# A change to a kernel

A Trainium2 kernel in raw Bass. Each change is traced through the code before it is run; then its result is given, and at the end why.

## The inputs

From the reference program:

~~~python
D_MODEL = 1024
BATCH = 1
SEQ = 512
DEPTH = 2
DEC_BATCH = 8
DEC_SEQ = 1
PAST_LEN = 1024
PAGE_SIZE = 128
N_A = DEPTH // 2
HEAD_DIM = 64
MIX_WIDTH = D_MODEL
MEM_HEADS = 4
MEM_WIDTH = MEM_HEADS * HEAD_DIM
SEQ_WIDTH = MIX_WIDTH - MEM_WIDTH
SSM_GROUP = 16
SSM_GROUPS = SEQ_WIDTH // SSM_GROUP
SSM_STATE = 64
FOX_HEADS = SEQ_WIDTH // HEAD_DIM
N_MEM = 256
D_FF = (11 * D_MODEL) // 4
CONV_W = 3
Q_BLOCK = 128
EPS = 1e-6
NEG_INF = -1e30
EIG_CLIP = -1e-4
ATTN_SCALE = HEAD_DIM ** -0.5
kernel_name = 's5_fox_yoco_decoder_step'
F32 = jnp.float32
~~~

The reference program's inputs, by name, type and shape:

~~~text
x_prompt: float32 [1, 512, 1024]
x_sample: float32 [8, 1, 1024]
state_ssm_re: float32 [1, 8, 48, 64]
state_ssm_im: float32 [1, 8, 48, 64]
cache_k: float32 [80, 128, 12, 64]
cache_v: float32 [80, 128, 12, 64]
cache_logf: float32 [80, 128, 12]
cache_mem_k: float32 [2, 8, 256, 4, 64]
cache_mem_v: float32 [2, 8, 256, 4, 64]
state_ffn_conv: float32 [2, 8, 2, 5632]
page_table: int32 [8, 8]
mem_prompt: float32 [1, 256, 1024]
w_in: float32 [2, 1024, 1024]
w_out: float32 [2, 1024, 1024]
norm_mix_pre: float32 [2, 1024]
norm_mix_post: float32 [2, 1024]
norm_ffn_pre: float32 [2, 1024]
norm_ffn_post: float32 [2, 1024]
mem_norm: float32 [2, 1024]
w_mem_kv: float32 [2, 1024, 512]
lam_re: float32 [1, 48, 64]
lam_im: float32 [1, 48, 64]
log_dt: float32 [1, 48]
b_re: float32 [1, 48, 64, 16]
b_im: float32 [1, 48, 64, 16]
c_re: float32 [1, 48, 16, 64]
c_im: float32 [1, 48, 16, 64]
d_skip: float32 [1, 768]
w_glu: float32 [1, 768, 768]
b_glu: float32 [1, 768]
kv_norm: float32 [1024]
w_kv: float32 [1024, 1548]
b_f: float32 [12]
w_up: float32 [2, 1024, 5632]
conv_w: float32 [2, 3, 5632]
conv_b: float32 [2, 5632]
w_down: float32 [2, 2816, 1024]
~~~

## The kernel

This version passes the check below. Parts that the changes do not touch are left out, as marked.

~~~python
import math
from contextlib import ExitStack
import numpy as np
import concourse.bass as bass
from concourse import mybir
F32 = mybir.dt.float32
F32R = mybir.dt.float32r
BF16 = mybir.dt.bfloat16
I32 = mybir.dt.int32
ALU = mybir.AluOpType
ACT = mybir.ActivationFunctionType
AX = mybir.AxisListType
P = 128
T = 512
NB = 8
NT = T + NB
HALF = ((0, 264), (264, NT))
D = 1024
KD = D // P
DFF = 2816
KF = DFF // P
KH = KF // 2
SEQW = 768
KS = SEQW // P
HEADS = 12
MEMH = 4
DH = 64
NMEM = 256
PAST = 1024
PAGE = 128
PAGES = PAST // PAGE
# ... lines 32 to 39 left out
NEG = -1e30
SCALE = DH ** -0.5
# ... lines 42 to 44 left out
class Own:
    def __init__(self, eng, step):
        self.eng, self.step, self.n, self.last = eng, step, 0, None
    def do(self, ins):
        self.n += 1
        ins.then_inc(self.step, 1)
        self.last = (self.step, self.n)
    def tell(self, ins, sem, value):
        ins.then_inc(sem, 1)
        self.last = (sem, value)
    def mark(self, sem):
        self.sync()
        self.eng.sem_inc(sem, 1)
    def sync(self):
        self.eng.wait_ge(*self.last)
# ... lines 60 to 74 left out
def misc_jobs():
    jobs = [("lam",), ("rows",), ("xsT",)] + [("xT", k) for k in range(KD)] + [("ms", "x0", 0), ("ms", "x0", 1)]
# ... lines 77 to 128 left out
AREAS = range(4, 10)
KV_PAGE, QB_PAGE = 10, 11
EXTRA = range(12, 16)
# ... lines 132 to 161 stand in the diff
    return min(6 + b, STEPS[0] - 1)
def stat_cols(units):
# ... lines 164 to 187 stand in the diff
    PH, PANELS = phases()
    J, FJ = misc_jobs(), fox_jobs()
    ctx = ExitStack()
    with ctx:
        def sb(name, shape, dt=F32):
            return ctx.enter_context(nc.sbuf_tensor(name, shape, dt))
        ident = sb("ident", [P, P])
        ones = sb("ones", [P, P])
# ... lines 196 to 204 left out
        newconv_at = nc.sbuf_base
        newconv = sb("newconv", [P, 2 * KF, 2 + NB])
        stats_at = nc.sbuf_base
        rstd = sb("rstd", [P, NT])
# ... lines 209 to 225 left out
        qrow = sb("qrow", [P, D])
# ... lines 227 to 248 left out
        free = split.at
        early = top - 5824
# ... lines 251 to 294 left out
        mem_x.append(dict(hi=b("mem_hi1", [P, KD, NMEM], F32R), lo=b("mem_lo1", [P, KD, NMEM], F32R)))
# ... lines 296 to 312 left out
        mb = [dict(v=a("mv0", [P, NB, 2, NMEM]), prod=a("mprod0", [P, 2, NMEM]), s_flat=a("ms0", [P, 2 * NB * MEMH + 32]),
# ... lines 314 to 332 left out
        lf = nc.alloc_sbuf_tensor_at("lf", [HEADS, 3, NT], F32, offset=kh_at + 4 * T * LF_HEAD)
# ... lines 334 to 336 left out
        qb = [a("qb0", [P, SEQW])]
# ... lines 338 to 347 left out
        heads.append(dict(prob=[a(f"prob{s}", [P, T]) for s in range(2)],
                          probT=[a(f"probT{s}", [P, T]) for s in range(2)],
                          onorm=nc.alloc_sbuf_tensor_at("onorm", [P, 4, 2, DH], F32, offset=logf_at)))
# ... lines 351 to 356 left out
        mb1.update(prod=mba("mprod1", [P, 2, NMEM]), s_flat=mba("ms1", [P, 2 * NB * MEMH + 32]),
                   dst=mba("mdst1", [P, 8, NB * MEMH]), mask=a("mem_mask1", [P, NMEM]))
        mb1["vm"] = mb1["prod"][:]
        mb.append(mb1)
        for m_ in mb:
            m_["s"] = m_["s_flat"][:, 0:2 * NB * MEMH].rearrange("p (b c h) -> p b c h", c=2, h=MEMH)
        areas = nc.alloc_sbuf_tensor_at("areas", [P, 6, KH * P], F32, offset=weights_at)
        spare = nc.alloc_sbuf_tensor_at("spare", [P, SEQW], F32, offset=(convw_at + 4 * 4 * 2 * KF + 31) // 32 * 32)
        page = [areas[:, 2 * n:2 * n + 2, KD * P:KH * P] for n in range(3)]
        page += [t.rearrange("p (a d) -> p a d", a=2) for t in (
# ... lines 367 to 378 stand in the diff
        big = [ctx.enter_context(nc.psum_tensor(f"big{n}", [P, 512], F32)) for n in range(4)]
# ... lines 380 to 389 left out
        def s_(name):
            if name not in S:
                S[name] = sem(name)
            return S[name]
# ... lines 394 to 405 left out
        def pv_bank(b):
            return fox[4] if b < PV_BESIDE else big[2 + (b - PV_BESIDE) % 2]
        def bank(job):
            return place(job)[0]
        def full(eng, job):
            _, made, _, before = place(job)
            eng.wait_ge(made, before + 1)
        def freed(own, ins, job):
            _, _, free_, before = place(job)
            own.tell(ins, free_, before + 1)
# ... lines 416 to 421 left out
        def _(sp):
# ... lines 423 to 428 left out
            def weights(name, src, after=None, start=0, stop=None):
                kb, n, base, _ = PH[name]
# ... lines 431 to 493 left out
            sp.wait_ge(s_("z_ready"), KS)
# ... lines 495 to 505 left out
            sp.wait_ge(s_("z_out"), 16 * KS)
# ... lines 507 to 586 left out
            def ffn_weights(l):
# ... lines 588 to 590 left out
                for f in range(2):
# ... lines 592 to 595 left out
                    kb, n, base, _ = PH[f"up{l}{f}"]
# ... lines 597 to 615 left out
            def page_load(n):
                before = page_before(n)
                if before is None and page_buffer(n) == QB_PAGE:
                    sp.wait_ge(s_("k_used"), NB * PAGES)
                elif before is None and page_buffer(n) in EXTRA:
                    sp.wait_ge(s_("s_done"), BANK0[1] + FIRST[1][FOX_PAIRS])
                elif before is not None and before < NB * PAGES:
                    sp.wait_ge(s_("k_used"), before + 1)
                elif before is not None:
                    sp.wait_ge(s_("v_used"), before - NB * PAGES + 1)
# ... lines 626 to 634 left out
            def beside_kv(i):
                store_k(i)
                if i == 5:
                    sp.wait_ge(s_("c_ready"), 1)
                    sp.wait_ge(s_("heads_set"), 1)
                    load(kh[DH:DH + 1, :, :], lf[:, 0, 0:T], "aug_in")
                if i == 7:
# ... lines 642 to 648 stand in the diff
            weights("win1", cols(I["w_in"][1]), beside_win1)
            wf = I["w_kv"].rearrange("(k p) n -> p k n", p=P)
            weights("kvf", lambda i: wf[:, :, 2 * SEQW:2 * SEQW + HEADS])
            weights("kv", cols(I["w_kv"]), beside_kv)
# ... lines 653 to 660 stand in the diff
            store(O["sample_k"].rearrange("b t h d -> (b t) (h d)"), kvs[0:NB, 0, :])
            store(O["sample_v"].rearrange("b t h d -> (b t) (h d)"), kvs[0:NB, 1, :])
# ... lines 663 to 673 stand in the diff
                for c in range(5):
# ... lines 675 to 682 left out
        def _(pool):
# ... lines 684 to 700 left out
            def lo(q, slot, kb):
                pool.wait_ge(hi_made, q + 1)
                pool.tensor_tensor(w_lo[slot][:, 0:kb, :], raw[slot][:, 0:kb, :],
                                   w_hi[slot][:, 0:kb, :].bitcast(F32), ALU.subtract).then_inc(lo_made, 1)
# ... lines 705 to 763 left out
            def s5_beside():
# ... lines 765 to 808 left out
                kb, _, base, _ = PH["glu"]
# ... lines 810 to 812 left out
            def k_products(first, stop):
                for n in range(first, stop):
                    b = n // PAGES
                    if n % PAGES == 0:
                        pool.wait_ge(s_("qb_ready"), b + 1)
                    pool.wait_ge(s_(page_in(n)[0]), page_in(n)[1])
                    p = page[page_buffer(n)]
# ... lines 820 to 826 stand in the diff
                    mask = block_diag[32 * q:32 * q + HEADS, :].rearrange("p (h d) -> p h d", d=DH)
                    own.do(pool.affine_select(out=mask, in_=mask, compare_op=ALU.not_equal, fill=1.0,
                                              base=-(HEADS // 2) * (q // 2),
# ... lines 830 to 836 stand in the diff
                    pool.wait_ge(lo_made, PH["win1"][2] + i + 1)
# ... lines 838 to 847 left out
            for name, (kb, n, base, _) in PH.items():
                if name == "win1":
# ... lines 850 to 853 left out
                        head_zeros(i)
# ... lines 855 to 864 stand in the diff
                    s5_beside()
# ... lines 866 to 868 left out
                first = 2 if name in ("glu", "up00", "up10") or n <= 2 else 0
# ... lines 870 to 876 left out
        def _(dve):
# ... lines 878 to 881 left out
            def evac(job, dst, src):
                full(dve, job)
                freed(own, V.tensor_copy(dst, src), job)
# ... lines 885 to 893 left out
            def lo(q):
                kb, slot = KD, q % 2
                dve.wait_ge(hi_made, q + 1)
                V.tensor_tensor(w_lo[slot][:, 0:kb, :], raw[slot][:, 0:kb, :],
                                w_hi[slot][:, 0:kb, :].bitcast(F32), ALU.subtract).then_inc(lo_made, 1)
            nstd = [0]
            def reciprocal_halves(name):
                nstd[0] += 1
                for n, (c0, c1) in enumerate(HALF):
                    _, _, rooted, before = place(("ms", name, n))
# ... lines 904 to 910 left out
            def reciprocal_mem():
                nstd[0] += 1
                _, _, rooted, before = place(("ms_mem",))
# ... lines 914 to 934 left out
            def tt(o, a_, b_, op):
                do(V.tensor_tensor(o, a_, b_, op))
                sync()
            def ts(o, a_, c0, c1, o0, o1):
                do(V.tensor_scalar(o, a_, c0, c1, o0, o1))
                sync()
# ... lines 941 to 1065 left out
            def mem_masked(l, m):
                dve.wait_ge(s_("blocks_set"), 2 * l + 1)
                full(dve, ("mpv", l))
                freed(own, V.tensor_tensor(m["vm"], bank(("mpv", l))[:].rearrange("p (h d) -> p h d", h=2),
                                           m["mask"][:].unsqueeze(1).to_broadcast([P, 2, NMEM]), ALU.mult),
                      ("mpv", l))
                sync()
                mark(s_("vmm_ready"))
            def mem_out(l, m):
                full(dve, ("mfin", l))
                pv = bank(("mfin", l))[:, 0:2 * 2 * 4].rearrange("p (h f g) -> p f h g", f=2, g=4)
                hi_, lo_ = (t_[:, 6:8, T:NT].rearrange("p f (h g) -> p f h g", g=4) for t_ in (x_hi, x_lo))
                do(V.tensor_copy(hi_, pv))
                sync()
# ... lines 1080 to 1116 stand in the diff
                p, units = BANKS[l][n]
                neg = ast[:, p % 2, 1, :]
                dve.wait_ge(s_("s_done"), BANK0[l] + n + 1)
                for i, (e, qi, c, w) in enumerate(units):
# ... lines 1121 to 1126 left out
            def head_norm(l, p):
                dve.wait_ge(s_("o_summed"), BANK0[l] + LAST[l][p] + 1)
                total, inv, onorm = ast[:, p % 2, 2, :], ast[:, p % 2, 3, :], heads[l]["onorm"]
# ... lines 1130 to 1298 left out
                    tell(V.tensor_tensor(o, srcv, h, ALU.subtract), s_("xlo_made"), stat[1] - 1 + c)
# ... lines 1300 to 1312 left out
            def post_norm(name, l, stat_name, nxt, nl):
# ... lines 1314 to 1316 left out
                for k in range(KD + 2):
# ... lines 1318 to 1320 left out
                    if 1 <= k <= KD:
                        dve.wait_ge(s_("y_scaled"), done + k)
# ... lines 1323 to 1354 left out
            def ffn(l):
                for f in range(2):
# ... lines 1357 to 1365 left out
                    with dve.Fori(0, KH) as it:
# ... lines 1367 to 1372 left out
                        for half in range(2):
# ... lines 1374 to 1382 left out
                            dve.wait_ge(s_("tap_made"), it * 2 + (2 * done + half + 1))
# ... lines 1384 to 1391 left out
                        dve.wait_ge(s_("silu_made"), it + (done + 1))
                        dve.wait_ge(s_("conv_made"), it * 2 + (2 * done + 2))
# ... lines 1394 to 1397 left out
                        V.tensor_tensor(h_lo[:, bass.ds(it, 1), :].rearrange("p a t -> p (a t)"), hf[:],
                                        h_hi[:, bass.ds(it, 1), :].rearrange("p a t -> p (a t)").bitcast(F32),
                                        ALU.subtract).then_inc(s_("h_made"), 1)
# ... lines 1401 to 1419 left out
            BH = NB * HEADS
            def past_sums():
                dve.wait_ge(s_("logf_in"), 16 * NB * PAGES)
                do(V.memset(pre[:, :, 0, :], 0.0))
# ... lines 1424 to 1435 stand in the diff
                    src = bank(("dc", a_))[:, 0:384].rearrange("p (b g h) -> p b g h", b=4, h=HEADS)
                    freed(own, V.tensor_tensor(pre[:, bs], cq[:, bs].unsqueeze(2).to_broadcast([P, 4, PAGES, HEADS]),
# ... lines 1438 to 1445 stand in the diff
                                       ALU.add))
# ... lines 1447 to 1460 stand in the diff
            for m in range(8):
# ... lines 1462 to 1479 left out
                elif m == 5:
                    sync()
                    mark(s_("q1_ready"))
                elif m == 6:
                    evac(("qrow", 1, 0), qrow[0:NB, 0:512], bank(("qrow", 1, 0))[0:NB, :])
# ... lines 1485 to 1494 stand in the diff
            do(V.tensor_tensor(z_[:, 0:264], big[2 * (q % 2)][0:HEADS, 0:264], rstd[0:HEADS, 0:264], ALU.mult))
            tell(V.tensor_tensor(z_[:, 264:NT], big[2 * (q % 2) + 1][0:HEADS, 0:256], rstd[0:HEADS, 264:NT], ALU.mult),
                 panel_read, q + 1)
# ... lines 1498 to 1519 stand in the diff
                    dve.wait_ge(s_(f"ktok_out{m % 2}"), 16 * (m // 2))
                if m < 6:
                    evac(("kvtok", m), ktok[m % 2][:], bank(("kvtok", m))[:].rearrange("p (c f) -> p c f", c=4))
                else:
                    evac(("kvtok", m), vtok[:, :, 2 * (m - 6):2 * (m - 5), 0:DH],
# ... lines 1525 to 1528 left out
                if m == LOGF_AT:
# ... lines 1530 to 1535 left out
                    idb = ident[0:NB, 0:NB].unsqueeze(2).to_broadcast([NB, NB, HEADS])
# ... lines 1537 to 1543 left out
            for m in range(12):
# ... lines 1545 to 1548 left out
                        dve.wait_ge(s_("kh_made"), m)
# ... lines 1550 to 1555 stand in the diff
            kv_out(11)
            k_scores(K_EARLY)
# ... lines 1558 to 1568 left out
                freed(own, V.tensor_tensor(lo_, o, hi_.bitcast(F32), ALU.subtract), ("fpv", b))
            row_max(1, 0)
            row_max(1, 1)
            for n in range(STEPS[1]):
                if n + 2 < NBANKS[1]:
                    row_max(1, n + 2)
                for p in LAST[1]:
                    if n == LAST[1][p] + 1:
                        head_norm(1, p)
# ... lines 1578 to 1614 stand in the diff
            pv_out(PV_BESIDE + 1)
            mem_out(1, m1)
            for b in range(PV_BESIDE + 2, NB):
# ... lines 1618 to 1627 left out
        def _(act):
# ... lines 1629 to 1749 left out
            for i in range(8):
# ... lines 1751 to 1754 left out
                if i >= 2:
                    mem_turned(i - 2)
                    if i == 2:
                        act.wait_ge(s_("z_out"), 16 * KS)
# ... lines 1759 to 1791 left out
            def decode_exp(s, n):
                act.wait_ge(s_("dexp_in"), n)
                tell(A.activation(s, s, ACT.Exp), s_("dexp"), n)
# ... lines 1795 to 1905 left out
            def ffn(l):
                for f in range(2):
                    base = PH[f"up{l}{f}"][2]
                    done = 22 * l + 11 * f
                    def work(it, half):
# ... lines 1911 to 1915 left out
                        act.wait_ge(s_("h_made"), it + (done + 1))
# ... lines 1917 to 1920 left out
                        if half == 1:
                            act.wait_ge(s_("conv_made"), it * 2 + (2 * done + 1))
# ... lines 1923 to 1955 left out
            kb, n, base, _ = PH["kv"]
            hi(KD, base + 1)
            act.wait_ge(s_("nabs_ready"), 1)
# ... lines 1959 to 1968 left out
            act.wait_ge(s_("k_used"), K_EARLY)
# ... lines 1970 to 1973 left out
            soft(1, 0)
# ... lines 1975 to 1982 stand in the diff
                    if Q_STEP[b] == n:
                        copy_query(b)
# ... lines 1985 to 1991 stand in the diff
            for a_ in range(2):
                for c in range(5):
                    n = P if c < 4 else NB
                    full(act, ("yT", c, a_))
                    freed(own, A.activation(ytok[c][0:n, 512 * a_:512 * a_ + 512], bank(("yT", c, a_))[0:n, :], ACT.Copy),
# ... lines 1997 to 1999 left out
        def _(pe):
# ... lines 2001 to 2017 left out
            def all_read(frees, jobs):
                for n, free_ in enumerate(frees):
                    pe.wait_ge(free_, (jobs - n + len(frees) - 1) // len(frees))
            def product(q, slot, kb, rhs, cols, wait_k=None, free=True, each=None):
# ... lines 2022 to 2037 left out
            def phase(name, rhs=xs_, cols=HALF, wait_k=None, each=None):
                kb, n, base, _ = PH[name]
# ... lines 2040 to 2051 left out
            def x_split(k):
                pe.wait_ge(s_("xlo_made"), nsplit[0] + k + 1)
# ... lines 2054 to 2066 left out
            def x_stats(name):
                done, o = nx[0], []
                nx[0] += KD
                def add(k):
                    if k == 0:
                        o.extend(take(("ms", name, n)) for n in range(2))
                    pe.wait_ge(s_("xsq_made"), done + k + 1)
# ... lines 2074 to 2238 left out
            def decode_turn(jT, st, BH, n):
                pe.wait_ge(s_("dmax1"), n)
                give(turn(take(jT)[0:BH, 0:P], st[:, 0, 0:BH], P), jT)
            def decode_max(jM, st, BH, n):
                pe.wait_ge(s_("dmax2"), n)
                give(pe.matmul(take(jM)[:, 0:BH], ones[0:BH, :], st[0:BH, 2, 0:BH], start=True, stop=True), jM)
            def decode_total(jD, st, BH, n):
                pe.wait_ge(s_("dsum"), n)
                give(pe.matmul(take(jD)[:, 0:BH], ones[:], st[:, 3, 0:BH], start=True, stop=True), jD)
            def q_rows(l, a_, ks):
                job = ("qrow", l, a_)
                o = take(job)
                for n, k in enumerate(ks):
                    src = y[:, k, T:NT] if (k >= 6 or l == 0) else qs[:, k, :]
                    c = n * P if l else (k - 4) * P
                    ins = turn(o[0:NB, c:c + P], src, P)
                give(ins, job)
            def mem_query(l, b):
# ... lines 2257 to 2263 stand in the diff
                    for c in range(2):
                        for g in range(4):
                            b = 4 * half + g
                            at = (2 * b + c) * MEMH
# ... lines 2268 to 2271 left out
            def mem_gather(l, m):
                pe.wait_ge(s_("vmm_ready"), l + 1)
                o = take(("mfin", l))
                for half in range(2):
                    for f in range(2):
                        at = (2 * half + f) * 4
# ... lines 2278 to 2332 left out
            for n in range(STEPS[0]):
# ... lines 2334 to 2346 left out
                for b in range(NB):
                    if mem_step(b) == n:
                        if b == 0:
                            pe.wait_ge(s_("qrow_ready"), 1)
# ... lines 2351 to 2353 left out
            kb, n_, base, _ = PH["glu"]
            for m in range(KS):
                product(base + m, (base + m) % 2, kb, xs_, HALF,
                        (lambda k: pe.wait_ge(s_("xlo_made"), nsplit[0] + 2 * k + 2)) if m == 0 else None)
# ... lines 2358 to 2372 left out
            def ffn(l):
                for f in range(2):
                    phase(f"up{l}{f}", wait_k=x_split if f == 0 else None,
                          each=x_stats(f"f{l}") if f == 0 else None)
# ... lines 2377 to 2383 left out
                    kb, n, base, _ = PH[f"down{l}{f}"]
# ... lines 2385 to 2396 left out
            def logf_turn():
                pe.wait_ge(s_("lf_ready"), 1)
                job = ("logf",)
                o = take(job)
                for c in range(4):
                    turn(o[:, 12 * c:12 * c + 12], lf[:, 1, c * P:c * P + P], HEADS)
                give(turn(o[0:NB, 48:60], lf[:, 1, T:NT], HEADS), job)
# ... lines 2404 to 2410 stand in the diff
                    o = take(("dc", a_))
                    bs = slice(4 * a_, 4 * a_ + 4)
                    pe.matmul(o[:, 0:384], tri[:], logf[:, bs].rearrange("p b g h -> p (b g h)"), start=True,
# ... lines 2414 to 2416 left out
            BH = NB * HEADS
            def spread_query(b):
                for a_ in range(2):
                    o = take(("q", b, a_))
                    give(pe.matmul(o[:, 0:384], sel[:, b, :], qrow[:, 384 * a_:384 * a_ + 384], start=True,
                                   stop=True), ("q", b, a_))
            def win1_queries(k):
                if k == 3:
# ... lines 2425 to 2439 stand in the diff
            pe.wait_ge(panel_read, q - 1)
            for k in range(KD):
                x_split(k)
                for n_, (w, r_) in enumerate(((w_hi, x_hi), (w_hi, x_lo), (w_lo, x_hi))):
                    for b_, (c0, c1) in enumerate(HALF):
                        ins = pe.matmul(big[2 * (q % 2) + b_][:, 0:c1 - c0], w[q % 2][:, k, :], r_[:, k, c0:c1],
# ... lines 2446 to 2451 stand in the diff
            def beside_kv(m):
                kv_turn(m)
                if m == LOGF_AT:
# ... lines 2455 to 2468 left out
            pe.wait_ge(s_("vtok_ready"), 6)
# ... lines 2470 to 2499 stand in the diff
                    ins.then_inc(s_("pv_done"), 1)
            def pv_sum(b):
                o = take(("fpv", b))
# ... lines 2503 to 2510 left out
            for n in range(STEPS[1]):
# ... lines 2512 to 2517 left out
                for b in Q_STEP:
                    if Q_STEP[b] == n:
                        spread_query(b)
# ... lines 2521 to 2534 stand in the diff
                if 0 <= n - MQ_AT < NB:
                    if n == MQ_AT:
# ... lines 2537 to 2557 stand in the diff
            phase("wout1")
# ... lines 2559 to 2586 left out
    arrays, ins, outs = {}, {}, {}
# ... lines 2588 to 2590 left out
        ins[name] = nc.dram_tensor(f"in_{name}", a.shape, mybir.dt.from_np(a.dtype), kind="ExternalInput").ap()
# ... lines 2592 to 2596 left out
~~~

## The check

Each version is built for the chip and then run in the instruction-level simulator with its race detector on. The run must end, and the outputs must be finite and agree with the reference within bounds. A version can fail by a data race, a semaphore race, a deadlock, NaN or inf, wrong values, a read of memory that it has not written, or a refusal by the build. The simulator fills memory that was never written with NaN and refuses most reads of bytes that still belong to an earlier tile.

## Change 1, to the kernel above

~~~diff
--- before.py
+++ after.py
@@ -132,30 +132,42 @@
 LF_HEAD = 8
 K_EARLY = 30
 Q_PANEL = {2: 2, 3: 5, 4: 9}
-Q_STEP = {5: 1, 6: 6, 7: 12}
-LOGF_AT, DECAY_AT = 1, 3
-K_STEP = 7 / 5
-K_FIRST = (3, 5)
-K_BEFORE_LO = (2, 5, 7, 9, 11, 13, 15, 17, 19, 21, 23, 25)
-K_BEHIND = K_BEFORE_LO[2:] + (27, 29)
-SOFT_AT = 25
-PV_AT = (30, 31, 32, 33, 34, 36, 38, 39)
-PV_BESIDE = len(PV_AT) // 2
+Q_STEP = {5: 4, 6: 12, 7: 19}
+LOGF_AT, DECAY_AT = 2, 4
+SPLITS_KV = 4 * KD + 3 * KS
+K_FIRST = (2, 3)
+K_BEFORE_LO = (3, 4, 6, 8, 10, 12, 14, 16, 18, 20, 22, 24)
+K_BEHIND = K_BEFORE_LO[2:] + (26, 28)
+HALF_B = NB // 2
+SOFT_AT = (2, 30)
+PV_AT = tuple(range(7, 39, 2))
+PV_BESIDE = len(PV_AT) // 4
 MQ_AT = 33
-def page_buffers():
-    early = [0, 1, 2, 3, KV_PAGE]
-    out = (early * NB * PAGES)[:K_EARLY]
-    late = [*AREAS, 0, 1, 2, 3]
-    out += (late * 4)[:NB * PAGES + len(late) - K_EARLY] + [QB_PAGE, *EXTRA]
-    last = {b: n for n, b in enumerate(out)}
-    pool = late + [QB_PAGE, *EXTRA]
-    kept = [b for b in pool if b not in AREAS]
-    while len(out) < 2 * NB * PAGES:
-        b = min(pool if len(out) < 2 * NB * PAGES - len(kept) else kept, key=lambda b: last[b])
-        last[b] = len(out)
-        out.append(b)
+def page_loads():
+    early, ks, vs = (0, 1, 2, 3, KV_PAGE), (0, 1, 2, 3, AREAS[5]), AREAS[0:5]
+    out = [(n, early[n % 5]) for n in range(K_EARLY)]
+    nk, nv, turn = K_EARLY, 0, 0
+    while nk < NB * PAGES:
+        if nk < K_EARLY + 4 or turn:
+            out.append((nk, ks[(nk - K_EARLY) % 5]))
+            nk, turn = nk + 1, 0
+        else:
+            out.append((NB * PAGES + nv, vs[nv % 5]))
+            nv, turn = nv + 1, 1
+    free = {b: i + (8 if n < NB * PAGES else 10) for i, (n, b) in enumerate(out)}
+    free.pop(KV_PAGE)
+    free.update({b: len(out) + 12 for b in (QB_PAGE, *EXTRA)})
+    kept = [b for b in free if b not in AREAS]
+    while nv < NB * PAGES:
+        b = min(free if nv < NB * PAGES - len(kept) else kept, key=lambda b: free[b])
+        free[b] = len(out) + 12
+        out.append((NB * PAGES + nv, b))
+        nv += 1
     return out
-PAGE_BUFFER = page_buffers()
+PAGE_LOADS = page_loads()
+PAGE_BUFFER = dict(PAGE_LOADS)
+LOADED_AT = {n: i for i, (n, _) in enumerate(PAGE_LOADS)}
+LAST_KEYS = LOADED_AT[NB * PAGES - 1]
 def pair_count(l, p):
     return p + MEMH // 2 if l else p - FOX_PAIRS
 def mem_step(b):
@@ -164,24 +176,26 @@
     u = sorted(2 * qi + e for e, qi, _, _ in units)
     return slice(u[0], u[-1] + 1, u[-1] - u[0] or 1)
 def scores_read(n):
-    return min(NB * PAGES, K_EARLY + int(K_STEP * n))
+    last = SOFT_AT[1]
+    return K_EARLY + min(n, last) * (NB * PAGES - K_EARLY) // last
 def page_buffer(n):
     return PAGE_BUFFER[n]
 def page_use(n):
-    return sum(page_buffer(i) == page_buffer(n) for i in range(n + 1))
+    return sum(b == page_buffer(n) for _, b in PAGE_LOADS[0:LOADED_AT[n] + 1])
 def page_in(n):
     b = page_buffer(n)
     i = b - QB_PAGE
     return (f"page_in{b}", 16 * page_use(n)) if i < 0 else (f"mkpage_in{i}", 16 * (page_use(n) + len(range(i, NB, MK))))
 def page_before(n):
-    return max((i for i in range(n) if page_buffer(i) == page_buffer(n)), default=None)
+    return next((i for i, b in PAGE_LOADS[LOADED_AT[n] - 1::-1] if b == page_buffer(n)), None) if LOADED_AT[n] else None
 def fox_jobs():
     jobs = []
     for n in range(STEPS[1]):
         jobs += [("q", b, a) for b in Q_STEP if Q_STEP[b] == n for a in range(2)]
         jobs += [("OT", 1, p) for p in LAST[1] if n == LAST[1][p] + 2]
-        jobs += [("fmaxT",)] * (n == SOFT_AT + 1) + [("fmax",)] * (n == SOFT_AT + 2) + [("fden",)] * (n == SOFT_AT + 4)
-        jobs += [("fpv", b) for b in range(PV_BESIDE) if n == PV_AT[2 * b + 1] + 1]
+        for i, at in enumerate(SOFT_AT):
+            jobs += [("fmaxT", i)] * (n == at + 1) + [("fmax", i)] * (n == at + 2) + [("fden", i)] * (n == at + 4)
+        jobs += [("fpv", b) for b in range(PV_BESIDE) if n == PV_AT[4 * b + 3] + 1]
         jobs += [("mq", 1, b) for b in range(NB) if n == MQ_AT + b]
     return {name: j for j, name in enumerate(jobs)}
 def program(nc, I, O):
@@ -367,12 +381,14 @@
             spare[:], *(areas[:, n, 0:SEQW] for n in range(len(AREAS))), kv_page[:],
             qb[1][:], *(e_[:] for e_ in extra))]
         a = Arena(stats_at + 4 * NT, stats_end + 4 * NMEM)
-        sc_flat = a("sc", [P, NB * (PAGES + 1) * HEADS + 32 - HEADS])
-        sc = sc_flat[:, 0:NB * (PAGES + 1) * HEADS].rearrange("p (b g h) -> p b g h", g=PAGES + 1, h=HEADS)
+        sc_flat = a("sc", [P, 2, HALF_B * (PAGES + 1) * HEADS + 32 - HEADS])
+        sc = [sc_flat[:, i, 0:HALF_B * (PAGES + 1) * HEADS].rearrange("p (b g h) -> p b g h", g=PAGES + 1, h=HEADS)
+              for i in range(2)]
         pre = a("pre", [P, NB, PAGES, HEADS])
-        fst = a("fst", [P, 7, NB * HEADS])
+        fst = a("fst", [P, 6, NB * HEADS])
         lmask = fst[0:NB, 4, :].rearrange("r (b h) -> r b h", h=HEADS)
-        block_diag, vm = qb[0][:, 0:SEQW // 2], qb[0][:, SEQW // 2:SEQW]
+        block_diag = nc.alloc_sbuf_tensor_at("block_diag", [P, SEQW // 2], F32, offset=newconv_at)[:]
+        vm = rstd[:, 0:SEQW // 2]
         z_dram = nc.dram_tensor("z_scratch", [SEQW, NT], F32, kind="Internal").ap()
         y_dram = nc.dram_tensor("y_scratch", [SEQW, NT], F32, kind="Internal").ap()
         assert nc.sbuf_base == nc_base
@@ -642,7 +658,7 @@
                     sp.wait_ge(s_("logf_ready"), 2)
                     store(O["prompt_logf"][0].rearrange("(c p) h -> p c h", p=P), lft[:, 0:4, :])
                     store(O["sample_logf"].rearrange("b t h -> (b t) h"), lfs[:])
-                used = 0 if i < 2 else K_FIRST[i - 2] if i < 4 else K_BEHIND[i - 4]
+                used = K_BEHIND[i - 4] if i >= 4 else K_FIRST[i // 2] if i else 0
                 while loaded[0] < K_EARLY and (page_before(loaded[0]) or 0) < used:
                     page_load(loaded[0])
                     loaded[0] += 1
@@ -653,8 +669,7 @@
             for n in range(loaded[0], K_EARLY):
                 page_load(n)
             sp.wait_ge(panel_done, PH["kv"][2] + 12)
-            v_at = PAGE_BUFFER.index(QB_PAGE) + 1
-            for n in range(K_EARLY, v_at):
+            for n, _ in PAGE_LOADS[K_EARLY:LAST_KEYS + 1]:
                 page_load(n)
             for c in range(4):
                 store(O["prompt_v"][0, c * P:(c + 1) * P], vtok[:, c, :, 0:DH])
@@ -663,11 +678,11 @@
             sp.wait_ge(s_("s_done"), BANK0[1] + FIRST[1][FOX_PAIRS])
             load(mk1[:].rearrange("p b c n -> p (b c) n"),
                  I["cache_mem_k"][1].rearrange("b (c p) h d -> p (b c) (h d)", p=P), "mk1_in")
-            for n in range(v_at, 2 * NB * PAGES):
+            for n, _ in PAGE_LOADS[LAST_KEYS + 1:]:
                 page_load(n)
-                if n == 3 * NB * PAGES // 2:
+                if n == 13 * NB * PAGES // 8:
                     mem_v(1, mb[1])
-            sp.wait_ge(s_("v_used"), max(n for n in range(2 * NB * PAGES) if page_buffer(n) in AREAS) + 1 - NB * PAGES)
+            sp.wait_ge(s_("v_used"), max(n for n, b in PAGE_LOADS if b in AREAS) + 1 - NB * PAGES)
             weights("wout1", cols(I["w_out"][1]))
             ffn_weights(1)
             for a_ in range(2):
@@ -820,7 +835,7 @@
                     own.tell(pool.tensor_tensor(p, p, qb[b % 2][:].rearrange("p (a d) -> p a d", a=2), ALU.mult),
                              s_("k_product"), n + 1)
             def diagonal():
-                own.sync()
+                pool.wait_ge(s_("k_used"), K_EARLY)
                 own.do(pool.memset(block_diag, 0.0))
                 own.sync()
                 for q in range(4):
@@ -830,7 +845,6 @@
                                               pattern=[[-1, HEADS // 2], [0, DH]], channel_multiplier=1))
                     own.sync()
                 own.mark(s_("blocks_set"))
-                pool.wait_ge(s_("k_used"), K_EARLY)
                 mem_mask(mb[1])
             def head_zeros(i):
                 if i in (3, 4):
@@ -855,10 +869,13 @@
                     continue
                 if name == "kv":
                     for i in range(n):
+                        if i == 1:
+                            pool.wait_ge(s_("xlo_made"), SPLITS_KV)
                         k_products(K_BEFORE_LO[i - 1] if i else 0, K_BEFORE_LO[i])
                         lo(base + i, (base + i) % 2, kb)
-                    k_products(K_BEFORE_LO[n - 1], NB * PAGES)
+                    k_products(K_BEFORE_LO[n - 1], K_EARLY + 2)
                     diagonal()
+                    k_products(K_EARLY + 2, NB * PAGES)
                     continue
                 if name == "win0":
                     s5_tables()
@@ -1080,37 +1097,37 @@
                 freed(own, V.tensor_tensor(lo_, pv, hi_.bitcast(F32), ALU.subtract), ("mfin", l))
                 sync()
                 mark(s_("mem_done"))
-            def decode_max(s, st, H):
-                do(V.tensor_reduce(st[:, 0, 0:NB * H].rearrange("p (b h) -> p b h", h=H),
+            def decode_max(s, st, H, nb=NB):
+                do(V.tensor_reduce(st[:, 0, 0:nb * H].rearrange("p (b h) -> p b h", h=H),
                                    s.rearrange("p b g h -> p b h g"), AX.X, ALU.max))
                 sync()
                 mark(s_("dmax1"))
-            def decode_spread(st, H, jT, n):
-                BH = NB * H
+            def decode_spread(st, H, jT, n, nb=NB):
+                BH = nb * H
                 mx, dg = st[:, 1, 0:BH], st[:, 2, 0:BH]
                 full(dve, jT)
                 freed(own, V.tensor_reduce(mx[0:BH, 0:1], bank(jT)[0:BH, 0:P], AX.X, ALU.max), jT)
                 sync()
                 tell(V.tensor_scalar(dg[0:BH, :], ident[0:BH, 0:BH], mx[0:BH, 0:1], None, ALU.mult, ALU.bypass),
                      s_("dmax2"), n)
-            def decode_shift(s, H, pgs, jM):
+            def decode_shift(s, H, pgs, jM, nb=NB):
                 full(dve, jM)
-                mb_ = bank(jM)[:, 0:NB * H].rearrange("p (b h) -> p b h", h=H).unsqueeze(2).to_broadcast([P, NB, pgs, H])
+                mb_ = bank(jM)[:, 0:nb * H].rearrange("p (b h) -> p b h", h=H).unsqueeze(2).to_broadcast([P, nb, pgs, H])
                 freed(own, V.tensor_tensor(s, s, mb_, ALU.subtract), jM)
                 sync()
                 mark(s_("dexp_in"))
-            def decode_sum(s, st, H, n):
+            def decode_sum(s, st, H, n, nb=NB):
                 dve.wait_ge(s_("dexp"), n)
-                do(V.tensor_reduce(st[:, 3, 0:NB * H].rearrange("p (b h) -> p b h", h=H),
+                do(V.tensor_reduce(st[:, 3, 0:nb * H].rearrange("p (b h) -> p b h", h=H),
                                    s.rearrange("p b g h -> p b h g"), AX.X, ALU.add))
                 sync()
                 mark(s_("dsum"))
-            def decode_scale(s, st, H, pgs, jD, n):
-                inv = st[:, 4, 0:NB * H]
+            def decode_scale(s, st, H, pgs, jD, n, nb=NB):
+                inv = st[:, 4, 0:nb * H]
                 full(dve, jD)
-                freed(own, V.reciprocal(inv, bank(jD)[:, 0:NB * H]), jD)
-                sync()
-                iv = inv.rearrange("p (b h) -> p b h", h=H).unsqueeze(2).to_broadcast([P, NB, pgs, H])
+                freed(own, V.reciprocal(inv, bank(jD)[:, 0:nb * H]), jD)
+                sync()
+                iv = inv.rearrange("p (b h) -> p b h", h=H).unsqueeze(2).to_broadcast([P, nb, pgs, H])
                 tell(V.tensor_tensor(s, s, iv, ALU.mult), s_("dp_ready"), n)
                 sync()
             def row_max(l, n):
@@ -1424,12 +1441,12 @@
                 sync()
                 for pg in range(1, PAGES):
                     tt(pre[:, :, pg, :], pre[:, :, pg - 1, :], logf[:, :, pg - 1, :], ALU.add)
-                tot = fst[:, 5, 0:BH].rearrange("p (b h) -> p b h", h=HEADS)
+                tot = fst[:, 3, 0:BH].rearrange("p (b h) -> p b h", h=HEADS)
                 tt(tot, pre[:, :, PAGES - 1, :], logf[:, :, PAGES - 1, :], ALU.add)
             def past_decay():
-                evac(("dtot",), fst[:, 6, 0:BH], bank(("dtot",))[:, 0:BH])
-                sync()
-                cq = fst[:, 6, 0:BH].rearrange("p (b h) -> p b h", h=HEADS)
+                evac(("dtot",), fst[:, 5, 0:BH], bank(("dtot",))[:, 0:BH])
+                sync()
+                cq = fst[:, 5, 0:BH].rearrange("p (b h) -> p b h", h=HEADS)
                 for a_ in range(2):
                     full(dve, ("dc", a_))
                     bs = slice(4 * a_, 4 * a_ + 4)
@@ -1438,8 +1455,9 @@
                                                src, ALU.subtract), ("dc", a_))
             def new_scores():
                 snew, idneg = fst[0:NB, 0, 0:HEADS], fst[0:NB, 0, 16:16 + NB]
-                do(V.memset(sc_flat[:, NB * (PAGES + 1) * HEADS:], 0.0))
-                do(V.memset(sc[:, :, PAGES, :], NEG))
+                do(V.memset(sc_flat[:, :, HALF_B * (PAGES + 1) * HEADS:], 0.0))
+                for i in range(2):
+                    do(V.memset(sc[i][:, :, PAGES, :], NEG))
                 for a_ in range(2):
                     tt(kvq[:], kvs[0:NB, 0, 384 * a_:384 * a_ + 384], qrow[0:NB, 384 * a_:384 * a_ + 384], ALU.mult)
                     do(V.tensor_reduce(snew[:, 6 * a_:6 * a_ + 6], kvq[:].rearrange("p (h d) -> p h d", d=DH), AX.X,
@@ -1447,14 +1465,18 @@
                     sync()
                 do(V.tensor_scalar(idneg, ident[0:NB, 0:NB], -NEG, NEG, ALU.mult, ALU.add))
                 ts(snew, snew, SCALE, None, ALU.mult, ALU.bypass)
-                idb = ident[0:NB, 0:NB].unsqueeze(2).to_broadcast([NB, NB, HEADS])
-                tt(sc[0:NB, :, PAGES, :], idb, snew.unsqueeze(1).to_broadcast([NB, NB, HEADS]), ALU.mult)
-                tt(sc[0:NB, :, PAGES, :], sc[0:NB, :, PAGES, :], idneg.unsqueeze(2).to_broadcast([NB, NB, HEADS]), ALU.add)
+                for i in range(2):
+                    bs = slice(HALF_B * i, HALF_B * i + HALF_B)
+                    idb = ident[0:NB, bs].unsqueeze(2).to_broadcast([NB, HALF_B, HEADS])
+                    tt(sc[i][0:NB, :, PAGES, :], idb, snew.unsqueeze(1).to_broadcast([NB, HALF_B, HEADS]), ALU.mult)
+                    tt(sc[i][0:NB, :, PAGES, :], sc[i][0:NB, :, PAGES, :],
+                       idneg[:, bs].unsqueeze(2).to_broadcast([NB, HALF_B, HEADS]), ALU.add)
             done = [0]
             def k_scores(upto):
                 for n in range(done[0], upto):
                     dve.wait_ge(s_("k_product"), n + 1)
-                    tell(V.tensor_reduce(sc[:, n // PAGES, n % PAGES, :].rearrange("p (a h) -> p a h", a=2),
+                    b = n // PAGES
+                    tell(V.tensor_reduce(sc[b // HALF_B][:, b % HALF_B, n % PAGES, :].rearrange("p (a h) -> p a h", a=2),
                                          page[page_buffer(n)].rearrange("p a (h d) -> p a h d", d=DH), AX.X, ALU.add),
                          s_("k_used"), n + 1)
                 done[0] = upto
@@ -1485,10 +1507,11 @@
                     evac(("qrow", 1, 1), qrow[0:NB, 512:SEQW], bank(("qrow", 1, 1))[0:NB, 0:256])
                     sync()
                     mark(s_("qrow_ready"))
+                    k_scores(K_FIRST[0])
             sync()
             mark(s_("q1_ready"))
             pre_norm("kv", 0)
-            k_scores(K_FIRST[0])
+            k_scores(K_FIRST[1])
             q = PH["kvf"][2]
             dve.wait_ge(panel_done, q + 1)
             z_, m_, l_ = lf[:, 0, :], lf[:, 1, :], lf[:, 2, :]
@@ -1498,22 +1521,19 @@
             sync()
             dve.wait_ge(s_("bf_in"), 16)
             ts(z_, z_, bf[:, 0:1], None, ALU.add, ALU.bypass)
-            ts(m_, z_, -1.0, None, ALU.mult, ALU.bypass)
-            tell(V.tensor_tensor(m_, m_, z_, ALU.min), s_("nabs_ready"), 1)
-            dve.wait_ge(s_("log_made"), 1)
-            tell(V.scalar_tensor_tensor(m_, z_, 0.0, l_, ALU.min, ALU.subtract), s_("lf_ready"), 1)
-            sync()
-            do(V.memset(z_, 1.0))
-            sync()
-            do(V.tensor_tensor_scan(l_[:, 0:T], z_[:, 0:T], m_[:, 0:T], 0.0, ALU.mult, ALU.add))
-            sync()
-            do(V.tensor_scalar(lf[:, 0, 0:T], l_[:, 0:T], -1.0, None, ALU.mult, ALU.bypass))
-            sync()
-            mark(s_("c_ready"))
-            evac(("qrow", 1, 2), qrow[0:NB, SEQW:D], bank(("qrow", 1, 2))[0:NB, 0:256])
-            sync()
-            mark(s_("qrow_ready"))
-            k_scores(K_FIRST[1])
+            tell(V.scalar_tensor_tensor(m_, z_, -1.0, z_, ALU.mult, ALU.min), s_("nabs_ready"), 1)
+            def log_forget():
+                dve.wait_ge(s_("log_made"), 1)
+                tell(V.scalar_tensor_tensor(m_, z_, 0.0, l_, ALU.min, ALU.subtract), s_("lf_ready"), 1)
+                sync()
+                do(V.memset(l_, 1.0))
+            def decay_row():
+                do(V.tensor_tensor_scan(z_[:, 0:T], l_[:, 0:T], m_[:, 0:T], 0.0, ALU.mult, ALU.subtract))
+                sync()
+                mark(s_("c_ready"))
+                evac(("qrow", 1, 2), qrow[0:NB, SEQW:D], bank(("qrow", 1, 2))[0:NB, 0:256])
+                sync()
+                mark(s_("qrow_ready"))
             dve.wait_ge(s_("heads_set"), 3)
             def kv_out(m):
                 if 2 <= m < 6:
@@ -1550,6 +1570,10 @@
                 read_panel(q, lambda n, c0, c1: kvT[:, c0:c1])
                 sync()
                 mark(s_("kvT_ready"))
+                if m == 0:
+                    log_forget()
+                elif m == 1:
+                    decay_row()
                 k_scores(K_BEHIND[m])
                 if m:
                     kv_out(m - 1)
@@ -1578,37 +1602,40 @@
                     elif n == LAST[1][p] + 3:
                         head_lo(1, p)
                 k_scores(scores_read(n))
-                if n == SOFT_AT:
-                    assert done[0] == NB * PAGES
-                    sync()
-                    past = sc[:, :, 0:PAGES, :].rearrange("p b g h -> p b (g h)")
-                    do(V.scalar_tensor_tensor(past, past, SCALE, pre[:].rearrange("p b g h -> p b (g h)"), ALU.mult,
-                                              ALU.add))
-                    sync()
-                    decode_max(sc, fst, HEADS)
-                elif n == SOFT_AT + 1:
-                    decode_spread(fst, HEADS, ("fmaxT",), 2)
-                elif n == SOFT_AT + 2:
-                    decode_shift(sc, HEADS, PAGES + 1, ("fmax",))
-                elif n == SOFT_AT + 3:
-                    decode_sum(sc, fst, HEADS, 2)
-                elif n == SOFT_AT + 4:
-                    decode_scale(sc, fst, HEADS, PAGES + 1, ("fden",), 2)
-                    dve.wait_ge(s_("blocks_set"), 2)
+                for i, at in enumerate(SOFT_AT):
+                    st, bs = fst[:, :, HALF_B * HEADS * i:HALF_B * HEADS * (i + 1)], slice(HALF_B * i, HALF_B * i + HALF_B)
+                    if n == at:
+                        assert done[0] >= HALF_B * PAGES * (i + 1)
+                        sync()
+                        past = sc[i][:, :, 0:PAGES, :].rearrange("p b g h -> p b (g h)")
+                        do(V.scalar_tensor_tensor(past, past, SCALE, pre[:, bs].rearrange("p b g h -> p b (g h)"),
+                                                  ALU.mult, ALU.add))
+                        sync()
+                        decode_max(sc[i], st, HEADS, HALF_B)
+                    elif n == at + 1:
+                        decode_spread(st, HEADS, ("fmaxT", i), 2 + i, HALF_B)
+                    elif n == at + 2:
+                        decode_shift(sc[i], HEADS, PAGES + 1, ("fmax", i), HALF_B)
+                    elif n == at + 3:
+                        decode_sum(sc[i], st, HEADS, 2 + i, HALF_B)
+                    elif n == at + 4:
+                        decode_scale(sc[i], st, HEADS, PAGES + 1, ("fden", i), 2 + i, HALF_B)
+                        if i == 0:
+                            dve.wait_ge(s_("blocks_set"), 2)
                 for b in range(PV_BESIDE):
-                    if n == PV_AT[2 * b + 1]:
+                    if n == PV_AT[4 * b + 3]:
                         pv_masked(b)
-                    elif n == PV_AT[2 * b + 1] + 1:
+                    elif n == PV_AT[4 * b + 3] + 1:
                         pv_out(b)
                 if 0 <= n - MQ_AT < NB:
                     mem_sample(1, mb[1], n - MQ_AT)
             m1 = mb[1]
             mem_max(1, m1)
-            decode_spread(m1["dst"], MEMH, ("mmaxT", 1), 3)
+            decode_spread(m1["dst"], MEMH, ("mmaxT", 1), 4)
             pv_masked(PV_BESIDE)
             decode_shift(m1["s"], MEMH, 2, ("mmax", 1))
-            decode_sum(m1["s"], m1["dst"], MEMH, 3)
-            decode_scale(m1["s"], m1["dst"], MEMH, 2, ("mden", 1), 3)
+            decode_sum(m1["s"], m1["dst"], MEMH, 4)
+            decode_scale(m1["s"], m1["dst"], MEMH, 2, ("mden", 1), 4)
             pv_out(PV_BESIDE)
             pv_masked(PV_BESIDE + 1)
             mem_masked(1, m1)
@@ -1975,8 +2002,9 @@
             for n in range(STEPS[1]):
                 if n + 1 < NBANKS[1]:
                     soft(1, n + 1)
-                if n == SOFT_AT + 3:
-                    decode_exp(sc, 2)
+                for i, at in enumerate(SOFT_AT):
+                    if n == at + 3:
+                        decode_exp(sc[i], 2 + i)
                 if n < NBANKS[1]:
                     copy_turned(1, n)
                 for b in Q_STEP:
@@ -1985,7 +2013,7 @@
                 for p in LAST[1]:
                     if n == LAST[1][p] + 2:
                         head_hi(1, p)
-            decode_exp(mb[1]["s"], 3)
+            decode_exp(mb[1]["s"], 4)
             run("wout1", y_squares("wout1"), started=False, tail=post_root("o1"))
             post("f1", "ffn_pre", 1)
             ffn(1)
@@ -2257,7 +2285,7 @@
                 job = ("mq", l, b)
                 give(pe.matmul(take(job)[:, 0:256], sel[:, b, :], qrow[:, SEQW:D], start=True, stop=True), job)
             def mem_sums(l, m):
-                pe.wait_ge(s_("dp_ready"), 1 + 2 * l)
+                pe.wait_ge(s_("dp_ready"), 1 + 3 * l)
                 pe.wait_ge(s_("mv_in"), 16 * (l + 1))
                 o = take(("mpv", l))
                 for half in range(2):
@@ -2404,7 +2432,7 @@
             def decay_sums():
                 pe.wait_ge(s_("pre_ready"), 1)
                 o = take(("dtot",))
-                pe.matmul(o[:, 0:BH], ones[:], fst[:, 5, 0:BH], start=True, stop=False)
+                pe.matmul(o[:, 0:BH], ones[:], fst[:, 3, 0:BH], start=True, stop=False)
                 give(pe.matmul(o[:, 0:BH], ones[0:NB, :], lmask[:].rearrange("r b h -> r (b h)"), start=False,
                                stop=True), ("dtot",))
                 for a_ in range(2):
@@ -2425,15 +2453,17 @@
                     pe.wait_ge(s_("q1_ready"), 1)
                     q_rows(1, 0, range(0, 4))
                     q_rows(1, 1, range(4, 6))
-                elif k == KD - 1:
+            def spread_queries(k):
+                if k == 0:
                     pe.wait_ge(s_("qrow_ready"), 2)
                     spread_query(0)
+                elif k == 2:
                     spread_query(1)
             kb, n, base, _ = PH["win1"]
             first = x_stats("x1")
             for m in range(n):
                 product(base + m, (base + m) % 2, kb, xs_, HALF, x_split if m == 0 else None,
-                        each=first if m == 0 else win1_queries if m == 6 else None)
+                        each={0: first, 6: win1_queries, 7: spread_queries}.get(m))
             nsplit[0] += KD
             q = PH["kvf"][2]
             pe.wait_ge(lo_made, q + 1)
@@ -2446,6 +2476,7 @@
                                         start=(k == 0 and n_ == 0), stop=(k == KD - 1 and n_ == 2))
             ins.then_inc(panel_done, 1)
             nsplit[0] += KD
+            assert nsplit[0] == SPLITS_KV
             pe.wait_ge(s_("q1_ready"), 2)
             q_rows(1, 2, (6, 7))
             kb, n, base, _ = PH["kv"]
@@ -2470,30 +2501,29 @@
             pe.wait_ge(s_("masks_ready"), 1)
             pe.wait_ge(panel_read, PH["kv"][2] + 12)
             def pv(i):
-                b, half = i // 2, i % 2
-                if i == 0:
-                    pe.wait_ge(s_("dp_ready"), 2)
-                elif half == 0 and b < PV_BESIDE:
+                b, pair = i // 4, i % 4
+                half, o = b // HALF_B, pv_bank(b)
+                if i % (4 * HALF_B) == 0:
+                    pe.wait_ge(s_("dp_ready"), 2 + half)
+                if pair == 0 and 0 < b < PV_BESIDE:
                     pe.wait_ge(s_("vm_ready"), b)
-                elif half == 0 and b >= PV_BESIDE + 2:
+                elif pair == 0 and b >= PV_BESIDE + 2:
                     pe.wait_ge(s_("vm_ready"), b - 1)
-                o = pv_bank(b)
                 def probs(g):
-                    c = (b * (PAGES + 1) + g) * HEADS
-                    return sc_flat[:, c:c + 32]
-                for g0 in (4 * half, 4 * half + 2):
-                    for g in (g0, g0 + 1):
-                        n = NB * PAGES + b * PAGES + g
-                        pe.wait_ge(s_(page_in(n)[0]), page_in(n)[1])
-                    for e in range(2):
-                        for g in (g0, g0 + 1):
-                            r = 64 * e + 32 * (g % 2)
-                            n = NB * PAGES + b * PAGES + g
-                            ins = pe.matmul(o[r:r + 32, 0:384], probs(g), page[page_buffer(n)][:, e],
-                                            start=(g < 2), stop=(g == PAGES - 1))
-                            if e == 1:
-                                ins.then_inc(s_("v_used"), 1)
-                if half == 1:
+                    c = (b % HALF_B * (PAGES + 1) + g) * HEADS
+                    return sc_flat[:, half, c:c + 32]
+                gs = (2 * pair, 2 * pair + 1)
+                at = NB * PAGES + b * PAGES
+                for g in gs:
+                    pe.wait_ge(s_(page_in(at + g)[0]), page_in(at + g)[1])
+                for e in range(2):
+                    for g in gs:
+                        r = 64 * e + 32 * (g % 2)
+                        ins = pe.matmul(o[r:r + 32, 0:384], probs(g), page[page_buffer(at + g)][:, e],
+                                        start=(g < 2), stop=(g == PAGES - 1))
+                        if e == 1:
+                            ins.then_inc(s_("v_used"), 1)
+                if pair == 3:
                     for e in range(2):
                         ins = pe.matmul(o[64 * e:64 * e + 32, 0:384], probs(PAGES), kvs[:, 1, 384 * e:384 * e + 384],
                                         start=False, stop=True)
@@ -2521,14 +2551,16 @@
                 for p in LAST[1]:
                     if n == LAST[1][p] + 2:
                         head_turn(1, p)
-                if n == SOFT_AT + 1:
-                    decode_turn(("fmaxT",), fst, BH, 2)
-                elif n == SOFT_AT + 2:
-                    decode_max(("fmax",), fst, BH, 2)
-                elif n == SOFT_AT + 4:
-                    decode_total(("fden",), fst, BH, 2)
+                for i, at in enumerate(SOFT_AT):
+                    st = fst[:, :, BH // 2 * i:BH // 2 * (i + 1)]
+                    if n == at + 1:
+                        decode_turn(("fmaxT", i), st, BH // 2, 2 + i)
+                    elif n == at + 2:
+                        decode_max(("fmax", i), st, BH // 2, 2 + i)
+                    elif n == at + 4:
+                        decode_total(("fden", i), st, BH // 2, 2 + i)
                 for b in range(PV_BESIDE):
-                    if n == PV_AT[2 * b + 1] + 1:
+                    if n == PV_AT[4 * b + 3] + 1:
                         pv_sum(b)
                 if n in PV_AT:
                     pv(PV_AT.index(n))
@@ -2537,21 +2569,25 @@
                         pe.wait_ge(s_("qrow_ready"), 3)
                     mem_query(1, n - MQ_AT)
             all_read(fox_free, len(FJ))
-            m1, late = mb[1], 2 * PV_BESIDE
+            m1, late = mb[1], 4 * PV_BESIDE
             pv(late)
-            decode_turn(("mmaxT", 1), m1["dst"], BM, 3)
             pv(late + 1)
-            decode_max(("mmax", 1), m1["dst"], BM, 3)
+            decode_turn(("mmaxT", 1), m1["dst"], BM, 4)
             pv(late + 2)
-            decode_total(("mden", 1), m1["dst"], BM, 3)
+            pv(late + 3)
+            decode_max(("mmax", 1), m1["dst"], BM, 4)
+            pv(late + 4)
+            pv(late + 5)
+            decode_total(("mden", 1), m1["dst"], BM, 4)
             pv_sum(PV_BESIDE)
-            pv(late + 3)
+            pv(late + 6)
+            pv(late + 7)
             mem_sums(1, m1)
             pv_sum(PV_BESIDE + 1)
             mem_gather(1, m1)
             for b in range(PV_BESIDE + 2, NB):
-                pv(2 * b)
-                pv(2 * b + 1)
+                for pair in range(4):
+                    pv(4 * b + pair)
                 pv_sum(b)
             pe.wait_ge(s_("fox_done"), 1)
             pe.wait_ge(s_("mem_done"), 2)
~~~

### Trace

1. Hunks in diff order.
- Constants: `SOFT_AT` becomes (2, 30). `PV_AT` becomes 7, 9, ..., 37 (16 entries). `PV_BESIDE` = 4. `page_loads()` now interleaves key and value page loads.
- `scores_read`, `page_use`, `page_before` and `fox_jobs` follow load order and two softmax halves.
- Buffers: `sc` splits in two, `fst` has 6 rows, `block_diag` goes to `newconv_at`, `vm` to `rstd`.
- SP: the `used` rule of `beside_kv`, and loads in `PAGE_LOADS` order with waits on `k_used` and `v_used`.
- Pool: `diagonal()` moves between products 31 and 32, and a wait `xlo_made >= SPLITS_KV` is added.
- DVE: the decode helpers take `nb`, `fst` rows 5/6 become 3/5, and `log_forget`/`decay_row` move behind kv panels 0 and 1. `k_scores` points move, and the softmax runs twice.
- ACT: `decode_exp(sc[i], 2 + i)`, then 4.
- PE: `spread_queries`, two-page `pv(i)`, decode turns per half, and a new tail order.

2. Sizes. `sc_flat` goes from 8·9·12+20 = 884 to 2·(4·9·12+20) = 904 columns, +20. `fst` loses 96 columns. The arena shrinks. `block_diag` takes 384·4 = 1536 bytes and `newconv` has 44·10·4 = 1760, so it fits. `vm` takes 384 of the 520 columns of `rstd`. The arena starts at `stats_at + 4 * NT`, past `rstd`.

3. Is `rstd` still needed when `vm` is written? The kv panels read it on DVE. The first `pv_masked` is at step `PV_AT[3]` = 13, on the same engine, after `kv_out(11)` and the step syncs. The next norm needs wout1, which PE starts after `fox_done`. This closes. Whether the store of layer 0's `newconv` is awaited before `pool.memset(block_diag, 0.0)`, and what else sits at `newconv_at`, is in omitted lines.

4. Does the forget-gate arithmetic hold? `(z * -1) min z` = -|z|, as before. The scan with l = 1 gives state·1 - m, the negated running sum, which the old code formed with a second instruction. `log_forget` fills `l_` after a sync on its reader, and the scan comes one panel later, after `sync()` and `mark(kvT_ready)`. `lf_ready` is raised in panel 0 and used at `LOGF_AT` = 2. `c_ready` comes in panel 1 and is used at SP i == 5. This closes.

5. Early key pages. At SP i = 1, `used` is `K_FIRST[0]` = 2, so pages 5 and 6 wait for `k_used` 1 and 2. At i = 2 and 3 it is 3. Pool makes products 0..2 before `lo(base)`, so DVE's `k_scores(3)` after `pre_norm("kv", 0)` is fed. The new Pool wait sits at i == 1, after those three products, so `pre_norm` is not held by it. At m = 0 DVE wants 6 products and Pool makes them before lo 2. At m = 11 it wants 28, which Pool reaches in `k_products(24, 32)`. This closes. `k_scores(2)` at win1 m == 6 needs ACT's copy of query 0, whose place in the ACT stream is left out.

6. Does `diagonal()` block Pool? It waits for `k_used >= 30`. DVE reaches `k_scores(K_EARLY)` after kv panel 11 with products 0..29 already made. This closes.

7. `page_loads()` by hand. After 30 early pages, `nk < 34` gives K30, K31, K32, K33 in buffers 0, 1, 2, 3. Then `turn` alternates: V0 in buffer 4, K34 in buffer 9, V1 in 5, K35 in 0, V2 in 6, K36 in 1. In general V_j precedes K(34+j). Middle: V15 then K49. Last: nk = 63, j = 29, so V29 then K63. V29 goes to `vs[29 % 5]` = buffer 8, whose previous load is V24.

8. Waits of those loads. `page_load` for V29 has `before` = 64+24 = 88, so SP executes `sp.wait_ge(s_("v_used"), before - NB * PAGES + 1)`, that is v_used >= 25. The loop `for n, _ in PAGE_LOADS[K_EARLY:LAST_KEYS + 1]` is sequential on SP, so K63 is issued only after this wait passes.

9. When is `v_used` 25? `pv(i)` handles pages 2i and 2i+1 and increments twice. `PV_AT.index(29)` = 11, so after step 29 the count is 24. Page V24 belongs to `pv(12)` (b = 3, pair 0, g = 0), and `PV_AT[12]` = 31. So 25 is reached only inside PE step 31.

10. When is K63 required? `scores_read(29)` = 30 + 29·34//30 = 30 + 32 = 62. `scores_read(30)` = 30 + 34 = 64. In DVE step 30, `k_scores(64)` waits for `k_product` 63 and then 64. Pool's product 63 waits for `page_in(63)`, the load of K63. K62 follows V28, whose wait is v_used >= 24, met after step 29. So K62 arrives and K63 is the question.

11. Can PE reach `pv(12)` while DVE stands in step 30? In PE step 31 the loop over `SOFT_AT` comes before `if n in PV_AT`. With i = 1, at = 30, n == at + 1, it calls `decode_turn(("fmaxT", 1), st, BH // 2, 3)`, whose first line is `pe.wait_ge(s_("dmax1"), n)` with n = 3. Marks on `dmax1`: layer 0 memory is 1, half 0 is 2 at DVE step 2, half 1 is 3. The third is made by `decode_max(sc[1], ...)` in DVE step 30, after `k_scores(scores_read(30))`. Could another increment supply it? The memory softmax of layer 1 uses value 4 and runs after the loop. No.

12. The cycle: SP waits for v_used 25 before V29 and K63. PE would raise it in `pv(12)` but first waits for dmax1 3. DVE marks that only after product 63, and Pool waits for page K63 from SP. No timing breaks this ring. PE runs its stream in written order, so `pv(12)` cannot start ahead of the wait.

13. Check of step 7's count: could V29 already be loaded earlier or use another buffer? QB_PAGE and EXTRA enter only after the `while nk < NB * PAGES` loop, and `vs` has five members, so no. Would an earlier step block first? K(34+j) needs v_used j-4. At DVE step 28 `scores_read` = 61, so K60, j = 26, needs 22. PE steps through 27 give 22. Step 29 needs K61, j = 27, count 23, supplied by `pv(11)` at PE step 29. No softmax wait precedes `pv(11)` there. The certain stop is at 30/31.

14. Other places. `dp_ready` values 2, 3, 4 match `2 + half` and `1 + 3 * l`. `probs` stays inside 452 columns: 3·108+96+32 = 452. These close.

15. The printed lines close a four-engine ring on every schedule, for want of one value page. The unseen points (`newconv` overlay, ACT's query copy) are only possible faults. The forecast is a hang at fox step 30/31.

Verdict before the run: it deadlocks (chance of passing: 4 in 100).

### Result

The version deadlocked.

~~~text
DeadlockException: Deadlock detected!
simulate(): machine quiescent with 9 timeline(s) still parked — deadlock:
  Core 0: PL waits for SP, SP waits for PE, PE waits for DVE, DVE waits for PL.
  The program has branches, so an instruction said to be still to come may never run.
  Core 0: PL is stuck at I-3837 (TensorTensor, kernel.py:835): page_in3 (Sem166) is 192 and must be >= 208. SP I-2390 (DMACopy, kernel.py:441) would add 16, but comes 9 instructions after I-2363, where SP is stuck; 3 more instructions would add to it.
  Core 0: SP is stuck at I-2363 (TensorLoad, kernel.py:595): v_used (Sem182) is 24 and must be >= 25. PE I-13681 (Matmult, kernel.py:2522) would add 1, but comes 5 instructions after I-13674, where PE is stuck; 39 more instructions would add to it.
  Core 0: PE is stuck at I-13674 (EventSemaphore, just before kernel.py:2113): dmax1 (Sem219) is 2 and must be >= 3. DVE I-5804 (EventSemaphore, just before kernel.py:1591) would add 1, but comes 3 instructions after I-5797, where DVE is stuck; 1 more instruction would add to it.
  Core 0: DVE is stuck at I-5797 (TensorReduce, kernel.py:1479): k_product (Sem196) is 63 and must be >= 64. PL I-3837 (TensorTensor, kernel.py:835) would add 1, but PL is stuck at it.
  Core 0: ACT is stuck at I-7781 (EventSemaphore, just before kernel.py:1803): nmax_ready (Sem214) is 41 and must be >= 
~~~

## Trying a fix

Steps 7 to 12 found this ring: `page_in3` 192 of 208 is page K63, held behind V29's `v_used` 24 of 25, `dmax1` 2 of 3 and `k_product` 63 of 64. The repair tried here is to issue the last key page ahead of V29.

~~~diff
--- before.py
+++ after.py
@@ -149,5 +149,5 @@
     nk, nv, turn = K_EARLY, 0, 0
     while nk < NB * PAGES:
-        if nk < K_EARLY + 4 or turn:
+        if nk < K_EARLY + 4 or nk == NB * PAGES - 1 or turn:
             out.append((nk, ks[(nk - K_EARLY) % 5]))
             nk, turn = nk + 1, 0
~~~

K63 now follows K62 and waits only for `k_used` 59; V28 before them needs `v_used` 24, given by `pv(11)` in step 29. V29 becomes the first late load, again in buffer 8, and `pv(14)` needs it only in step 35. It now stands behind SP's `s_done` wait, which likely ends near step 28. The overlays in left-out lines and the untested tail remain the main risk. Chance of passing: 77 in 100.

The patched version passed the check.

The pass confirms that the ring is gone; the patched version was not run on a chip. It cures the fault: K63 needs no value-page release later than step 29. V29 gives up its place ahead of K63 and now follows the `prompt_v` stores and the `mk1` load. The forecast's step 28 for SP's `s_done` wait was a guess at left-out lines. By the code, an earlier `PV_AT[12]` is another place to mend.

## Why change 1 failed

The deciding rule comes from the code: each stream runs its waits in written order, and every increment in the ring lies behind another wait. Before the change SP loaded all key pages ahead of the first value page, so no key load stood behind a `v_used` wait. A chip would hang too; the Trainium skill's page on debugging hangs names an unsatisfiable set of semaphore waits as a cause.

The trace in hindsight. The forecast was right, and by the real cause; steps 7 to 12 decided it. Step 13's earlier loads also hold: K60 needs 22, K61 needs 23.

Two points rested on left-out lines: the overlay at `newconv_at`, that is, what else lies there and whether the store of `newconv` is awaited (step 3), and ACT's copy of query 0 (step 5). The run got past the early scores, since `k_product` reached 63, which settles the query copy. The failing run does not settle the overlay; the patched version keeps those lines and passes the check, which says nothing of the chip.

To carry over. When loads of two streams are interleaved on one in-order queue, compute for each load of one stream, the last included, which buffer release of the other it sits behind. Then check that the releasing instruction does not follow a wait that needs that load, directly or through other engines.
